# A change to a kernel

A Trainium2 kernel in raw Bass. Each change is traced through the code before it is run; then its result is given, and at the end why.

## The inputs

From the reference program:

~~~python
D_MODEL = 1024
BATCH = 1
SEQ = 256
DEPTH = 2
HEAD_DIM = 64
N_Q_HEADS = 8
N_KV_HEADS = 2
GQA_GROUP = N_Q_HEADS // N_KV_HEADS
ATTN_WIDTH = N_Q_HEADS * HEAD_DIM
KV_WIDTH = N_KV_HEADS * HEAD_DIM
WINDOW = 128
BLOCK = 128
CONV_WIDTH = D_MODEL - ATTN_WIDTH
CONV_KERNEL = 31
IN_PROJ_WIDTH = ATTN_WIDTH + 2 * KV_WIDTH + 2 * CONV_WIDTH
D_FF_DENSE = 2816
N_EXPERTS = 8
TOP_K = 2
D_FF_EXPERT = 3584
N_DENSE = (DEPTH + 1) // 2
N_MOE = DEPTH // 2
NORM_EPS = 1e-6
kernel_name = "hybrid_swa_sink_conformer_moe"
_drawn_inputs = setup_inputs
def setup_inputs(seed: int = 0) -> dict:
    key = jax.random.key(seed)
    ks = jax.random.split(key, 24)
    f32 = jnp.float32
    nrm = lambda k, shape, scale: jax.random.normal(k, shape, f32) * scale
    return {
        "x": nrm(ks[0], (BATCH, SEQ, D_MODEL), 1.0),
        "attn_norm_g": 1.0 + nrm(ks[1], (DEPTH, D_MODEL), 0.02),
        "w_in": nrm(ks[2], (DEPTH, D_MODEL, IN_PROJ_WIDTH), D_MODEL ** -0.5),
        "q_norm_g": 1.0 + nrm(ks[3], (DEPTH, HEAD_DIM), 0.02),
        "k_norm_g": 1.0 + nrm(ks[4], (DEPTH, HEAD_DIM), 0.02),
        "sinks": nrm(ks[5], (DEPTH, N_Q_HEADS), 0.5),
        "conv_w": nrm(ks[6], (DEPTH, CONV_KERNEL, CONV_WIDTH), CONV_KERNEL ** -0.5),
        "conv_b": nrm(ks[7], (DEPTH, CONV_WIDTH), 0.02),
        "conv_ln_g": 1.0 + nrm(ks[8], (DEPTH, CONV_WIDTH), 0.02),
        "conv_ln_b": nrm(ks[9], (DEPTH, CONV_WIDTH), 0.02),
        "w_out": nrm(ks[10], (DEPTH, D_MODEL, D_MODEL), D_MODEL ** -0.5),
        "ffn_norm_g": 1.0 + nrm(ks[11], (DEPTH, D_MODEL), 0.02),
        "dense_w_gate": nrm(ks[12], (N_DENSE, D_MODEL, D_FF_DENSE), D_MODEL ** -0.5),
        "dense_w_up": nrm(ks[13], (N_DENSE, D_MODEL, D_FF_DENSE), D_MODEL ** -0.5),
        "dense_w_down": nrm(ks[14], (N_DENSE, D_FF_DENSE, D_MODEL), D_FF_DENSE ** -0.5),
        "w_router": nrm(ks[15], (N_MOE, D_MODEL, N_EXPERTS), D_MODEL ** -0.5),
        "moe_w_gate": nrm(ks[16], (N_MOE, N_EXPERTS, D_MODEL, D_FF_EXPERT), D_MODEL ** -0.5),
        "moe_w_up": nrm(ks[17], (N_MOE, N_EXPERTS, D_MODEL, D_FF_EXPERT), D_MODEL ** -0.5),
        "moe_w_down": nrm(ks[18], (N_MOE, N_EXPERTS, D_FF_EXPERT, D_MODEL), D_FF_EXPERT ** -0.5),
    }
def setup_inputs(seed=0):
    import zlib
    import numpy as np
    out = dict(_drawn_inputs(seed))
    spreads = {}
    factors = {'q_norm_g': 3.058, 'k_norm_g': 5.324, 'sinks': 2.879}
    for name, (base, spread) in spreads.items():
        noise = np.random.default_rng([zlib.crc32(name.encode()), seed]).standard_normal(out[name].shape)
        drawn = base * np.exp(spread * noise) if base else spread * noise
        out[name] = __import__('jax').numpy.asarray(drawn.astype(out[name].dtype))
    for name, factor in factors.items():
        out[name] = (out[name] * factor).astype(out[name].dtype)
    return out
~~~

## The kernel

This version passes the check below. Parts that the changes do not touch are left out, as marked.

~~~python
from contextlib import ExitStack
import concourse.bass as bass
from concourse import mybir
# ... lines 4 to 9 stand in the diff
P = 128
WINDOW = 128
RAW_RING = 6
PART_RING = 3
SLOT = 2048
TERMS = ((0, 0), (0, 1), (1, 0))
def hybrid_trunk(nc, x, attn_norm_g, w_in, q_norm_g, k_norm_g, sinks, conv_w, conv_b, conv_ln_g,
                 conv_ln_b, w_out, ffn_norm_g, dense_w_gate, dense_w_up, dense_w_down,
                 w_router, moe_w_gate, moe_w_up, moe_w_down, out):
    _, S, D = x.shape
# ... lines 20 to 27 left out
    NE, EFF = moe_w_gate.shape[1], moe_w_gate.shape[3]
    NB = S // P
    KC = D // P
# ... lines 31 to 33 left out
    QUAD = 32
    TG = (TAPS + 3) // 4
    CG = CW // QUAD
# ... lines 37 to 55 left out
    with ExitStack() as ctx:
        def sb(name, shape, dt=F32):
            return ctx.enter_context(nc.sbuf_tensor(name, shape, dt))
        def sem(name):
            return ctx.enter_context(nc.semaphore(name))
# ... lines 61 to 69 left out
        cacc = sb("cacc", [P, CC, S])
        v_sb = sb("v_sb", [P, NB, KVW])
        sc0 = sb("sc0", [P, NH, P + 1])
        work_a = sb("work_a", [P, 3072])
        work_b = sb("work_b", [P, NH * (2 * P + 1)])
        warm = sb("warm", [P, 24])
        row_factor = sb("row_factor", [P, NB, 8])
        ndist = sb("ndist", [P, 2 * P])
# ... lines 78 to 84 stand in the diff
        qkg = sb("qkg", [P, 2, L])
        sink_b = sb("sink_b", [P, L, NH])
        eps_t = sb("eps_t", [P, 1])
        ss = sb("ss", [P, 4, NB])
        rms = sb("rms", [P, 4, NB])
        rstd = sb("rstd", [P, 4, NB])
        ss_half = sb("ss_half", [P, 4, 2])
        qkss = sb("qkss", [P, NB * (NH + NKV)])
        qkr = sb("qkr", [P, NB * (NH + NKV)])
        mx = sb("mx", [P, NB, NH])
        psums = sb("psums", [P, NB, NH])
        pinv = sb("pinv", [P, NB, NH])
        wr = sb("wr", [P, KC, QUAD])
        gcols = sb("gcols", [P, 2 * L * KC])
        iota_c = sb("iota_c", [P, P])
        tok_i = sb("tok_i", [P, NB], I32)
        slot_tok = sb("slot_tok", [P, NE], I32)
        base_e = sb("base_e", [P, NE])
# ... lines 103 to 112 stand in the diff
        exp_e = sb("exp_e", [P, NE])
        list_i = sb("list_i", [P, 2, NB], I32)
        place_a = sb("place_a", [P, NB, NE])
        place_b = sb("place_b", [P, 2, NB, NE])
        place_c = sb("place_c", [P, NE + 1, NE])
        tmp8 = sb("tmp8", [P, 2, NB, NE])
        top_l = sb("top_l", [P, 2, NB])
        top_w = sb("top_w", [P, 2, NB])
# ... lines 121 to 135 left out
        ps = ctx.enter_context(nc.psum_tensor("ps", [P, 8, 512], F32))
# ... lines 137 to 171 left out
        hT_plain = work_a[:, 0:KC * S].rearrange("p (k t) -> p k t", k=KC)
        lgT = work_a[:, 2048:2048 + S]
# ... lines 174 to 208 left out
        pool_consts = sem("pool_consts")
# ... lines 210 to 213 left out
        rms_done = sem("rms_done")
        rstd_done = sem("rstd_done")
        h_done = sem("h_done")
        h_turned = sem("h_turned")
# ... lines 218 to 252 left out
        x_added = sem("x_added")
        silu_done = sem("silu_done")
        prod_done = sem("prod_done")
        act_turned = sem("act_turned")
        act_high_done = sem("act_high_done")
        act_low_done = sem("act_low_done")
        hT_plain_done = sem("hT_plain_done")
        router_scaled = sem("router_scaled")
# ... lines 261 to 266 stand in the diff
        shifted = sem("shifted")
        zdiff_done = sem("zdiff_done")
        onehot_done = sem("onehot_done")
        over_ready = sem("over_ready")
        z_done = sem("z_done")
        counted = sem("counted")
        gathered = sem("gathered")
        tok_ready = sem("tok_ready")
        h_stored = sem("h_stored")
        lgT_ready = sem("lgT_ready")
# ... lines 277 to 317 left out
        def late_turned(j):
            return ps[:, 2 + j, :].rearrange("p (k t) -> p k t", k=2)
# ... lines 320 to 324 left out
        def overflow_passes(eng, n_passes, one_pass, at_end=None):
            with eng.If(n_passes > 0):
# ... lines 327 to 333 left out
                eng.sem_inc(passes_ended, 1)
# ... lines 335 to 341 left out
        def shifted_copy(half, j, g):
            return (hrep[half][QUAD * j:QUAD * (j + 1), :, g, :],
                    hpad[QUAD * g:QUAD * (g + 1), 2 * half:2 * half + 2, j:j + REP])
        block = ctx.enter_context(nc.Block())
        @block.sync
        def _(sp):
            def load(s, src, k, i=None, per=0):
                if s >= RAW_RING:
                    sp.wait_ge(w_low_done, at(i, per, s - RAW_RING + 1))
                if i is not None:
                    sp.sem_inc(slot_claimed, 1)
# ... lines 353 to 406 left out
            def constants():
# ... lines 408 to 415 left out
                sp.dma_start(wr[:, :, 0:NE], w_router.rearrange("o (k p) e -> p (o k) e", p=P)).then_inc(sinks_loaded, 16)
# ... lines 417 to 439 left out
        def _(pool):
            pool.sem_inc(y_free, 1)
            pool.memset(ident[:, :], 0.0).then_inc(ident_ready, 1)
            pool.wait_ge(ident_ready, 1)
            pool.affine_select(out=ident[:, :], in_=ident[:, :], compare_op=ALU.not_equal, fill=1.0, base=0,
                               pattern=[[-1, P]], channel_multiplier=1).then_inc(ident_ready, 1)
            pool.memset(tri[:, :], 1.0).then_inc(pool_consts, 1)
            pool.memset(tri8[:, :, :], 1.0).then_inc(pool_consts, 1)
            pool.iota(iota_c[:, :].bitcast(I32), pattern=[[1, P]], base=1, channel_multiplier=0).then_inc(pool_consts, 1)
            pool.iota(base_ei[:, :], pattern=[[P, NE]], base=0, channel_multiplier=0).then_inc(pool_consts, 1)
            pool.iota(ndist[:, :].bitcast(I32), pattern=[[1, 2 * P]], base=-P, channel_multiplier=-1).then_inc(pool_consts, 1)
            pool.wait_ge(pool_consts, 5)
            pool.affine_select(out=tri[:, :], in_=tri[:, :], compare_op=ALU.is_ge, fill=0.0, base=-1,
                               pattern=[[1, P]], channel_multiplier=-1).then_inc(pool_consts, 1)
            pool.affine_select(out=tri8[:, :, :], in_=tri8[:, :, :], compare_op=ALU.is_ge, fill=0.0, base=-1,
                               pattern=[[1, NE], [-1, NE]], channel_multiplier=0).then_inc(pool_consts, 1)
            pool.tensor_copy(iota_c[:, :], iota_c[:, :].bitcast(I32)).then_inc(pool_consts, 1)
            pool.tensor_copy(base_e[:, :], base_ei[:, :]).then_inc(pool_consts, 1)
            pool.tensor_copy(ndist[:, :], ndist[:, :].bitcast(I32)).then_inc(pool_consts, 1)
            pool.wait_ge(pool_consts, 10)
            pool.affine_select(out=ndist[:, :], in_=ndist[:, :], compare_op=ALU.is_ge, fill=-1e30, base=P,
                               pattern=[[-1, 2 * P]], channel_multiplier=1).then_inc(pool_consts, 1)
            pool.wait_ge(pool_consts, 11)
            pool.affine_select(out=ndist[:, :], in_=ndist[:, :], compare_op=ALU.is_ge, fill=-1e30, base=WINDOW - 1 - P,
                               pattern=[[1, 2 * P]], channel_multiplier=-1).then_inc(pool_consts, 1)
            pool.wait_ge(dve_consts, DVE_CONSTS)
            pool.wait_ge(landed[1], 16)
            for l in range(L):
                for i in range(TG):
                    n = min(4, TAPS - 4 * i)
                    pool.dma_start(tap_rows[CG * i:CG * (i + 1), l, 0:QUAD * n].rearrange("g (j c) -> g j c", j=n),
                                   conv_w[l, 4 * i:4 * i + n, :].rearrange("j (g c) -> g j c", c=QUAD)).then_inc(taps_loaded, 16)
            def conv(l):
# ... lines 473 to 477 left out
                for c in range(CC):
                    if c == 3:
                        pool.wait_ge(qk_ss_done, 2 * l + 1)
                    pool.tensor_tensor(wconv[c], mask[:, :].unsqueeze(1).unsqueeze(1).to_broadcast([P, TG, 4, QUAD]),
                                       taps[:, l, :, c, :].unsqueeze(3).to_broadcast([P, TG, 4, QUAD]), ALU.mult).then_inc(wconv_built, 1)
# ... lines 483 to 489 left out
            def link(ins):
                steps[0] += 1
                ins.then_inc(place_step, 1)
                pool.wait_ge(place_step, steps[0])
# ... lines 494 to 497 left out
            def list_tokens():
                pool.wait_ge(ranked, 1)
                for r in range(2):
                    link(pool.tensor_tensor(tmp8[:, r], selr[:, r], lg[:, :, :], ALU.mult))
                add_up(top_l[:, :, :], tmp8)
                link(pool.tensor_tensor(zt[:, :], top_l[:, 1], top_l[:, 0], ALU.subtract))
                pool.tensor_tensor(zt[:, :], zt[:, :], rstd[:, 3, :], ALU.mult).then_inc(zdiff_done, 1)
                pool.wait_ge(counts_copied, 1)
                link(pool.tensor_scalar(place_a[:, :, :], counts[:, 0:NB, :], float(NE), None, ALU.mult))
                link(pool.tensor_tensor(place_a[:, :, :], place_a[:, :, :], exp_e[:, :].unsqueeze(1).to_broadcast([P, NB, NE]), ALU.add))
                for r in range(2):
                    link(pool.tensor_tensor(place_b[:, r], selr[:, r], place_a[:, :, :], ALU.mult))
# ... lines 510 to 519 left out
            def place():
                link(pool.tensor_scalar(over_f[:, :], counts[:, NB, :], float(P), None, ALU.is_gt))
                link(pool.tensor_copy(over_i[:, :], over_f[:, :]))
                link(pool.tensor_copy(place_c[:, NE, :], over_f[:, :]))
                link(pool.tensor_tensor(place_c[:, 0:NE, :], tri8[:, :, :], over_f[:, :].unsqueeze(1).to_broadcast([P, NE, NE]), ALU.mult))
                add_up(before_f[:, :], place_c)
                pool.tensor_copy(before_i[:, :], before_f[:, :]).then_inc(over_ready, 1)
                link(pool.tensor_scalar(row_d[:, :], before_f[:, 0:NE], float(P), float(P * (NE - 2)), ALU.mult, ALU.add))
                link(pool.tensor_tensor(row_d[:, :], row_d[:, :], base_e[:, :], ALU.subtract))
                base = base_e[:, :].unsqueeze(1).to_broadcast([P, NB, NE])
                link(pool.tensor_tensor(place_a[:, :, :], counts[:, 0:NB, :], base, ALU.add))
                link(pool.tensor_scalar(place_a[:, :, :], place_a[:, :, :], float(-ZERO_ROW), None, ALU.add))
                link(pool.tensor_scalar(not_last[:, :], exp_e[:, :], float(NE - 1), None, ALU.is_lt))
                link(pool.tensor_scalar(place_d[:, :, :], counts[:, 0:NB, :], float(P), None, ALU.is_lt))
                link(pool.tensor_tensor(place_d[:, :, :], place_d[:, :, :], not_last[:, :].unsqueeze(1).to_broadcast([P, NB, NE]), ALU.mult))
                link(pool.tensor_tensor(place_d[:, :, :], place_d[:, :, :], place_a[:, :, :], ALU.mult))
                pick(row_i, place_d)
                link(pool.tensor_tensor(place_a[:, :, :], place_a[:, :, :], row_d[:, :].unsqueeze(1).to_broadcast([P, NB, NE]), ALU.add))
                link(pool.tensor_scalar(place_d[:, :, :], counts[:, 0:NB, :], float(P), None, ALU.is_ge))
                link(pool.tensor_tensor(place_d[:, :, :], place_d[:, :, :], place_a[:, :, :], ALU.mult))
                pick(late_i, place_d)
                for b in range(NB):
                    pool.tensor_scalar(onehot[:, b, NE - 1], iota_c[:, :], possel[:, b, NE - 1:NE], None, ALU.is_equal).then_inc(last_onehot, 1)
            def pick(rows, t):
                for r in range(2):
                    link(pool.tensor_tensor(place_b[:, r], selr[:, r], t[:, :, :], ALU.mult))
                add_up(row_f[:, :, :], place_b)
# ... lines 547 to 552 stand in the diff
            pool.wait_ge(cat_low_done, 4)
            pool.memset(cacc[:, :, :], 0.0).then_inc(pool_consts, 1)
            pool.wait_ge(pool_consts, 13)
            pool.dma_start(y_dram[ZERO_ROW:ZERO_ROW + 1, :], cacc[0:1, :, :].rearrange("p c t -> p (c t)")).then_inc(zeros_stored, 16)
            for m in range(MAX_OVER):
                pool.dma_start(y_dram[(NE - 1 + m) * P:(NE + m) * P, :], cacc[:, :, :].rearrange("p c t -> p (c t)")).then_inc(zeros_stored, 16)
            pool.wait_ge(zeros_stored, 16 * (MAX_OVER + 1))
            pool.iota(tok_i[:, :], pattern=[[P, NB]], base=0, channel_multiplier=1).then_inc(tok_ready, 1)
            pool.wait_ge(tok_ready, 1)
# ... lines 562 to 569 left out
            pool.wait_ge(rstd_done, 1)
            for b in range(NB):
                pool.dma_start(h_dram[b * P:(b + 1) * P, D:D + 8], row_factor[:, b, :]).then_inc(h_stored, 16)
# ... lines 573 to 578 left out
            def store(m, copied):
# ... lines 580 to 582 left out
                pool.sem_inc(y_free, 1)
            def fetch_rows(rows, done, fetched):
                for n, (b, r) in enumerate(ROWS):
                    if done + n:
                        pool.wait_ge(combined, done + n)
                    pool.indirect_dma_start(out=xrows[:, :], out_offset=None, in_=y_dram[:, :],
                                            in_offset=bass.IndirectOffsetOnAxis(ap=rows[:, r, b:b + 1], axis=0)).then_inc(fetched, 16)
# ... lines 590 to 595 left out
            pool.sem_inc(y_free, 1)
# ... lines 597 to 600 left out
        def _(act):
            def high(s, i=None, per=0):
# ... lines 603 to 605 left out
                act.activation(w_part[0][:, s % PART_RING, :], raw[:, s % RAW_RING, :], ACT.Copy).then_inc(w_high_done, 1)
            def turned_high(q, ks):
                for k in ks:
                    act.wait_ge(h_turned, KC // 2 * q + turned_bank(k) + 1)
                    if k % 4 > 1:
                        act.wait_ge(hT_low_done, KC * q + k - 1)
                    act.activation(hT[0][:, k, :], turned(k), ACT.Copy,
                                   scale=gcols[:, GAIN[q] + k:GAIN[q] + k + 1]).then_inc(hT_high_done, 1)
            def opening():
# ... lines 615 to 619 left out
                for n in range(2):
                    part = slice(n * SLOT // 4, (n + 1) * SLOT // 4)
                    act.activation(w_part[0][:, 0, part], raw[:, 0, part], ACT.Copy).then_inc(half_high_done, 1)
                turned_high(0, range(2, KC // 2))
                act.wait_ge(landed[0], 16)
                act.activation(w_part[0][:, 0, SLOT // 2:SLOT], raw[:, 0, SLOT // 2:SLOT], ACT.Copy).then_inc(w_high_done, 1)
                turned_high(0, range(KC // 2, KC))
                act.wait_ge(landed[1], 16)
                act.activation(w_part[0][:, 1, 0:SLOT // 2], raw[:, 1, 0:SLOT // 2], ACT.Copy).then_inc(half_high_done, 1)
                act.activation(w_part[0][:, 1, SLOT // 2:SLOT], raw[:, 1, SLOT // 2:SLOT], ACT.Copy).then_inc(w_high_done, 1)
# ... lines 630 to 632 left out
                for b in range(NB):
                    act.activation(rms[:, 0, b:b + 1], ss[:, 0, b:b + 1], ACT.Sqrt, scale=1.0 / D, bias=eps_t[:, :]).then_inc(rms_done, 1)
            def norm(q, slots, split=True):
# ... lines 636 to 639 left out
                act.activation(rms[:, q, 0:1], ss[:, q, 0:1], ACT.Sqrt, scale=1.0 / D, bias=eps_t[:, :]).then_inc(rms_done, 1)
                if split:
                    turned_high(q, range(KC // 2))
                if not split:
                    for j in range(2):
                        act.wait_ge(h_turned, KC // 2 * q + j + 1)
                        act.activation(hT_plain[:, j:4:2, :], ps[:, j, :].rearrange("p (k t) -> p k t", k=2), ACT.Copy).then_inc(hT_plain_done, 1)
                    for j in range(2):
# ... lines 648 to 662 stand in the diff
                    high(slot)
            def copy_rstd(q):
                act.wait_ge(rstd_spread, q + 1)
                act.activation(row_rstd, ps[:, 7 if q == 1 else 2, 0:S], ACT.Copy).then_inc(rstd_copied, 1)
            def conv_copy(l, c):
                act.wait_ge(conv_done, CC * l + c // 2 * 2 + 2)
                act.activation(cacc[:, c, :], ps[:, CONV_BANK + c // 2, c % 2 * S:(c % 2 + 1) * S], ACT.Identity, bias=pcol[:, 0, l, c:c + 1]).then_inc(conv_copied, 1)
            tables = [0]
# ... lines 671 to 673 left out
            def front(l):
# ... lines 675 to 694 left out
                for t in range(NB):
                    act.activation(q_sq[:, t, :], ps[:, t, :], ACT.Square, scale=rstd[:, 2 * l, t:t + 1]).then_inc(qk_sq_done, 1)
# ... lines 697 to 699 left out
                for t in range(NB):
                    act.activation(k_sq[:, t, :], kv[:, t, 0:KVW], ACT.Square, scale=rstd[:, 2 * l, t:t + 1]).then_inc(qk_sq_done, 1)
                for t in range(NB):
                    act.activation(v_sb[:, t, :], kv[:, t, KVW:2 * KVW], ACT.Copy, scale=rstd[:, 2 * l, t:t + 1]).then_inc(v_done, 1)
# ... lines 704 to 708 left out
                act.activation(kT[:, :, :], ps[:, 3, :].rearrange("p (g t) -> p g t", g=NKV), ACT.Copy, scale=qkg[:, 1, l:l + 1]).then_inc(qkT_done, 1)
                act.wait_ge(qk_turned, 2 * l + 2)
                act.activation(qT[:, :, :], ps[:, 0:2, :].rearrange("p a (j t) -> p (a j) t", j=2), ACT.Copy, scale=qkg[:, 0, l:l + 1]).then_inc(qkT_done, 1)
# ... lines 712 to 723 left out
                def turn_copied(m):
                    act.wait_ge(p_turned, 3 * l + m + 1)
                    bank = PROB_BANK[m]
                    act.activation(pT[:, m, :, :], ps[:, bank:bank + 2, :].rearrange("p a (h q) -> p (a h) q", h=4), ACT.Copy).then_inc(pT_done, 1)
                def attended(t):
                    act.wait_ge(pv_done, NB * l + t + 1)
                    act.activation(cat[0][:, 0:HP, t * P:(t + 1) * P], ps[:, t, :].rearrange("p (j q) -> p j q", j=HP), ACT.Copy).then_inc(cat_high_done, 1)
# ... lines 731 to 748 left out
                for c in range(CC):
                    act.activation(cacc[:, c, :], cacc[:, c, :], ACT.Silu, scale=pcol[:, 1, l, c:c + 1],
                                   bias=pcol[:, 2, l, c:c + 1]).then_inc(silu_c, 1)
                    if c % 2:
                        act.wait_ge(silu_c, CC * l + c + 1)
                        act.activation(cat[0][:, CC + c - 1:CC + c + 1, :], cacc[:, c - 1:c + 1, :], ACT.Copy).then_inc(cat_high_done, 1)
                high(b + 10)
                load_table(ACT.Sqrt)
            def gather_high(i, per, e):
                for j in range(2):
                    act.wait_ge(gathered, at(i, 2 * per, 2 * e + j + 1))
                    act.activation(xg[0][:, 4 * j:4 * j + 4, e % 2, :], ps[:, (3, 6)[j], :].rearrange("p (k c) -> p k c", k=4), ACT.Copy).then_inc(xg_high_done, 1)
            def act_copy(n, k, i, per_n):
                act.wait_ge(act_turned, at(i, per_n, n + k + 1))
                act.activation(act_part[0][:, k % 2, :], ps[:, 2, :], ACT.Copy).then_inc(act_high_done, 1)
            def expert_steps(s, n, e, experts, following, i, pers):
                per_s, per_n, per_e = pers
                for k in range(experts * EG):
# ... lines 767 to 787 left out
                    if i is None and k == LAST_STEP:
                        act.wait_ge(slot_turned, 1)
                        act.activation(slot_of[:, :, :], ps[:, 3, 0:NB * P].rearrange("p (b t) -> p b t", b=NB), ACT.Copy).then_inc(slot_copied, 1)
                    if i is None and last:
                        for hf in range(2):
                            act.wait_ge(y_half, hf + 1)
                            act.activation(y_part[0][:, hf * 512:(hf + 1) * 512], ps[:, 4 + hf, :], ACT.Copy).then_inc(y_high_done, 1)
                    elif k % EG == EG - 1:
# ... lines 796 to 798 left out
                        act.activation(y_sb, ps[:, 4:6, :].rearrange("p a n -> p (a n)"), ACT.Copy).then_inc(y_copied, 1)
# ... lines 800 to 802 left out
            act.sem_inc(y_copied, 1)
# ... lines 804 to 814 left out
            act.activation(act_part[0][:, 0, :], prod_t, ACT.Copy).then_inc(act_high_done, 1)
            high(b + 4)
            for f in range(DG - 1):
                u = f % 2
                t = b + 2 + 3 * f
                high(t + 3)
                act.wait_ge(dense_scaled, f + 2)
                act.activation(silu_t, silu_t, ACT.Silu).then_inc(silu_done, 1)
                high(t + 4)
                act.wait_ge(prod_done, f + 2)
                act.activation(act_part[0][:, 1 - u, :], prod_t, ACT.Copy).then_inc(act_high_done, 1)
                high(t + 5)
            front(1)
# ... lines 828 to 835 stand in the diff
                act.wait_ge(first_gathered, 2 * (k // 4) + k % 2 + 1)
                if k % 4 > 1:
                    act.wait_ge(first_low_done, k - 1)
                act.activation(xg[0][:, k, 0, :], first_rows(k), ACT.Copy, scale=gcols[:, GAIN[3] + k:GAIN[3] + k + 1]).then_inc(first_high_done, 1)
            act.wait_ge(first_high_done, KC)
            act.sem_inc(xg_high_done, 2)
            act.wait_ge(zdiff_done, 1)
            act.activation(zt[:, :], zt[:, :], ACT.Exp).then_inc(z_done, 1)
# ... lines 844 to 862 left out
        def _(dve):
            steps = [0]
            def link(ins):
                steps[0] += 1
                ins.then_inc(dve_step, 1)
                dve.wait_ge(dve_step, steps[0])
            def low(s, i=None, per=0):
                dve.wait_ge(w_high_done, at(i, per, s + 1))
                r, q = s % RAW_RING, s % PART_RING
                dve.tensor_tensor(w_part[1][:, q, :], raw[:, r, :], w_part[0][:, q, :], ALU.subtract).then_inc(w_low_done, 1)
            def low_half(s, n):
                dve.wait_ge(w_high_done, s + 1)
                part = slice(n * SLOT // 2, (n + 1) * SLOT // 2)
                dve.tensor_tensor(w_part[1][:, s % PART_RING, part], raw[:, s % RAW_RING, part], w_part[0][:, s % PART_RING, part],
                                  ALU.subtract).then_inc((second_half_low, w_low_done)[n], 1)
            def turned_low(q, ks):
                for k in ks:
                    dve.wait_ge(hT_high_done, KC * q + k + 1)
                    dve.scalar_tensor_tensor(out=hT[1][:, k, :], in0=turned(k), scalar=gcols[:, GAIN[q] + k:GAIN[q] + k + 1],
                                             in1=hT[0][:, k, :], op0=ALU.mult, op1=ALU.subtract).then_inc(hT_low_done, 1)
            def spread(q):
                for b in range(NB):
                    dve.wait_ge(rms_done, 2 * q + b + 1)
                    link(dve.reciprocal(rstd[:, q, b:b + 1], rms[:, q, b:b + 1]))
                    dve.tensor_scalar(diag[:, b, :], ident[:, :], rstd[:, q, b:b + 1], None, ALU.mult).then_inc(diag_done, 1)
            def by_row_rstd(out_, in_):
                return dve.tensor_tensor(out_, in_, row_rstd.unsqueeze(1).to_broadcast([P, 2, S]), ALU.mult)
            HALVES = [(0, slice(0, D)), (1, slice(0, D // 2)), (1, slice(D // 2, D))]
            def add_rows(q, n):
# ... lines 892 to 899 left out
                if q == 2:
                    dve.scalar_tensor_tensor(out=xr[:, b, cols], in0=y, scalar=rstd[:, 1, b:b + 1], in1=xr[:, b, cols],
# ... lines 902 to 904 left out
            def opening():
# ... lines 906 to 908 left out
                for n in range(2):
                    part = slice(n * SLOT // 4, (n + 1) * SLOT // 4)
                    dve.wait_ge(half_high_done, n + 1)
                    dve.tensor_tensor(w_part[1][:, 0, part], raw[:, 0, part], w_part[0][:, 0, part], ALU.subtract).then_inc(half_low_done, 1)
                turned_low(0, range(2, KC // 2))
                dve.wait_ge(w_high_done, 1)
                dve.tensor_tensor(w_part[1][:, 0, SLOT // 2:SLOT], raw[:, 0, SLOT // 2:SLOT], w_part[0][:, 0, SLOT // 2:SLOT], ALU.subtract).then_inc(w_low_done, 1)
                turned_low(0, range(KC // 2, KC))
                dve.wait_ge(half_high_done, 3)
                dve.tensor_tensor(w_part[1][:, 1, 0:SLOT // 2], raw[:, 1, 0:SLOT // 2], w_part[0][:, 1, 0:SLOT // 2], ALU.subtract).then_inc(second_half_low, 1)
# ... lines 919 to 926 left out
                low_half(s, 0)
                spread(q)
                low_half(s, 1)
                low(s + 1)
            def norm_for_routing():
                add_rows(3, 0)
                add_rows(3, 1)
                low(S_MOE + 1)
# ... lines 935 to 944 stand in the diff
                dve.scalar_tensor_tensor(out=xrows[:, :], in0=xrows[:, :], scalar=fetched_rows[:, D:D + 1],
                                         in1=gnorm[:, 1, :], op0=ALU.mult, op1=ALU.mult).then_inc(rows_scaled, 1)
            def scale_rows(n):
                for b, cols in HALVES[n:n + 1]:
                    dve.scalar_tensor_tensor(out=h_td[:, b, cols], in0=xr[:, b, cols], scalar=rstd[:, 3, b:b + 1],
                                             in1=gnorm[:, 1, cols], op0=ALU.mult, op1=ALU.mult).then_inc(h_done, 1)
            def bias_and_max(l, t):
                n = P * (t + 1)
                dve.wait_ge(pool_consts, 12)
# ... lines 954 to 964 left out
            def normalise(l, t):
                n = P * (t + 1)
                dve.wait_ge(exp_done, NH * (NB * l + t + 1))
                link(dve.reciprocal(pinv[:, t, :], psums[:, t, :]))
                dve.tensor_tensor(scores[t][:, :, 0:n], scores[t][:, :, 0:n],
                                  pinv[:, t, :].unsqueeze(2).to_broadcast([P, NH, n]), ALU.mult).then_inc(probs_done, 1)
            def front(l):
# ... lines 972 to 1011 left out
                link(dve.reciprocal(qkr[:, :], qkr[:, :]))
                link(dve.tensor_tensor(qkr_b, qkr_b, rstd[:, 2 * l, :].unsqueeze(2).to_broadcast([P, NB, NH + NKV]), ALU.mult))
                kr = qkr_b[:, :, NH:].unsqueeze(3).to_broadcast([P, NB, NKV, HD])
# ... lines 1015 to 1017 left out
                dve.tensor_tensor(q_n.rearrange("p b (h d) -> p b h d", d=HD), ps[:, 0:2, :].rearrange("p b (h d) -> p b h d", d=HD),
                                  qkr_b[:, :, 0:NH].unsqueeze(3).to_broadcast([P, NB, NH, HD]), ALU.mult).then_inc(qk_ready, 1)
# ... lines 1020 to 1029 left out
                def attended_low(t):
                    dve.wait_ge(cat_high_done, 4 * l + t + 1)
                    dve.tensor_tensor(cat[1][:, 0:HP, t * P:(t + 1) * P], ps[:, t, :].rearrange("p (j q) -> p j q", j=HP),
                                      cat[0][:, 0:HP, t * P:(t + 1) * P], ALU.subtract).then_inc(cat_low_done, 1)
# ... lines 1034 to 1037 left out
                dve.tensor_tensor(cacc[:, :, :], cacc[:, :, :], ps[:, 2, 0:S].unsqueeze(1).to_broadcast([P, CC, S]), ALU.subtract).then_inc(ln_step, 1)
                dve.wait_ge(ln_sq_done, l + 1)
                dve.tensor_reduce(ln_total[1], ln_sq.rearrange("p c t -> p t c"), AX.X, ALU.add).then_inc(ln_added, 1)
                attended_low(1)
                dve.wait_ge(ln_sd_done, l + 1)
                link(dve.reciprocal(ln_r, ln_sd))
                dve.tensor_tensor(cacc[:, :, :], cacc[:, :, :], ln_r.unsqueeze(1).to_broadcast([P, CC, S]), ALU.mult).then_inc(ln_step, 1)
                for c in range(0, CC, 2):
                    dve.wait_ge(cat_high_done, 4 * l + 3 + c // 2)
                    dve.tensor_tensor(cat[1][:, CC + c:CC + c + 2, :], cacc[:, c:c + 2, :], cat[0][:, CC + c:CC + c + 2, :], ALU.subtract).then_inc(cat_low_done, 1)
# ... lines 1048 to 1071 stand in the diff
            def first_low():
                for k in range(KC):
                    dve.wait_ge(first_high_done, k + 1)
                    dve.scalar_tensor_tensor(out=xg[1][:, k, 0, :], in0=first_rows(k), scalar=gcols[:, GAIN[3] + k:GAIN[3] + k + 1],
                                             in1=xg[0][:, k, 0, :], op0=ALU.mult, op1=ALU.subtract).then_inc(first_low_done, 1)
                dve.wait_ge(first_low_done, KC)
                dve.sem_inc(xg_low_done, 2)
            def weigh():
                dve.wait_ge(z_done, 1)
                link(dve.tensor_scalar(den[:, :], zt[:, :], 1.0, None, ALU.add))
                link(dve.reciprocal(top_w[:, 0], den[:, :]))
                link(dve.tensor_tensor(top_w[:, 1], zt[:, :], top_w[:, 0], ALU.mult))
                link(dve.tensor_tensor(last_t[:, :, :], selr[:, :, :, NE - 1], top_w[:, :, :], ALU.mult))
# ... lines 1085 to 1092 left out
            def gather_low(i, per, e):
                for j in range(2):
                    dve.wait_ge(xg_high_done, at(i, 2 * per, 2 * e + j + 1))
                    dst = xg[1][:, 4 * j:4 * j + 4, e % 2, :]
                    dve.tensor_tensor(dst, ps[:, (3, 6)[j], :].rearrange("p (k c) -> p k c", k=4),
                                      xg[0][:, 4 * j:4 * j + 4, e % 2, :], ALU.subtract).then_inc(xg_low_done, 1)
            def y_low(hf):
                dve.wait_ge(y_high_done, hf + 1)
                dve.tensor_tensor(y_part[1][:, hf * 512:(hf + 1) * 512], ps[:, 4 + hf, :],
                                  y_part[0][:, hf * 512:(hf + 1) * 512], ALU.subtract).then_inc(y_low_done, 1)
# ... lines 1103 to 1106 left out
            def act_low(n, k, i, per_n):
                dve.wait_ge(act_high_done, at(i, per_n, DG + n + k + 1))
                dve.tensor_tensor(act_part[1][:, k % 2, :], ps[:, 2, :], act_part[0][:, k % 2, :], ALU.subtract).then_inc(act_low_done, 1)
# ... lines 1110 to 1152 left out
            dve.memset(wr[:, :, :], 0.0).then_inc(dve_consts, 1)
            dve.memset(ones[:, :], 1.0).then_inc(dve_consts, 1)
# ... lines 1155 to 1157 left out
            dve.memset(tap_rows[3 * QUAD:4 * QUAD, :, 3 * QUAD:4 * QUAD], 0.0).then_inc(dve_consts, 1)
            dve.memset(zero_r[:, :].bitcast(F32), 0.0).then_inc(dve_consts, 1)
            dve.wait_ge(ident_ready, 2)
            dve.tensor_reduce(mask[:, :], ident[:, :].rearrange("p (j c) -> p c j", c=QUAD), AX.X, ALU.add).then_inc(prm_ready, 1)
# ... lines 1162 to 1173 left out
            dve.tensor_tensor(act_part[1][:, 0, :], prod_t, act_part[0][:, 0, :], ALU.subtract).then_inc(act_low_done, 1)
            low(b + 4)
            for f in range(DG - 1):
# ... lines 1177 to 1187 left out
                dve.tensor_tensor(act_part[1][:, 1 - u, :], prod_t, act_part[0][:, 1 - u, :], ALU.subtract).then_inc(act_low_done, 1)
# ... lines 1189 to 1203 left out
            def one_pass(e, m):
                dve.tensor_scalar(pos[:, :, :], possel[:, :, :], -float(P), None, ALU.add).then_inc(shifted, 1)
                dve.wait_ge(shifted, m + 1)
                for b in range(NB):
                    dve.tensor_tensor(onehot[:, b], iota_c[:, :].unsqueeze(1).to_broadcast([P, NE, P]),
                                      pos[:, b, :].unsqueeze(2).to_broadcast([P, NE, P]), ALU.is_equal).then_inc(onehot_done, 1)
# ... lines 1210 to 1224 left out
        def _(pe):
            def mm(out_, lhsT, rhs, start, stop=False):
                return pe.matmul(out_, lhsT, rhs, start=start, stop=stop, skip_group_check=True)
            def terms(out_, tokens, tidx, weights, widx, start, stop, weights_move=True):
                for n, (a, w) in enumerate(TERMS):
# ... lines 1230 to 1232 left out
                    last = mm(out_, lhsT, rhs, start and n == 0, stop and n == 2)
# ... lines 1234 to 1241 left out
            def turn(b, ks):
                for j in ks:
                    for bank in range(2):
                        for k in (4 * j + bank, 4 * j + bank + 2):
                            last = pe.transpose(turned(k)[:, b * P:(b + 1) * P], xr[:, b, k * P:(k + 1) * P], ident[:, :])
                        if b == NB - 1:
                            last.then_inc(h_turned, 1)
# ... lines 1249 to 1253 left out
            def turn_rest(q):
                pe.wait_ge(x_added, 3 * (q - 1) + 3)
                turn(1, (1,))
            def spread_rstd(q):
                pe.wait_ge(diag_done, NB * (q + 1))
                for b in range(NB):
                    last = mm(ps[:, 7 if q == 1 else 2, b * P:(b + 1) * P], ones[:, :], diag[:, b, :], True, True)
                last.then_inc(rstd_spread, 1)
            def first_slots(q, s, outs):
                for m in range(2):
                    w = [part_slot(n, s + m, 8) for n in range(2)]
                    for ks in (range(KC // 2), range(KC // 2, KC)):
# ... lines 1266 to 1271 left out
                        for k in ks:
# ... lines 1273 to 1276 left out
                            if q and m == 0 and k == 3:
                                turn_rest(q)
# ... lines 1279 to 1284 left out
            def front(l):
# ... lines 1286 to 1334 left out
                for t in range(NB):
# ... lines 1336 to 1339 left out
                    for h in range(NH):
                        r, m = h % 2, head_place(h)
                        o = ps[:, T1_BANK[m // per_bank] if t else 2 + m // per_bank, (m % per_bank) * n:(m % per_bank + 1) * n]
                        last = mm(o, qT[r * HD:(r + 1) * HD, h // 2, t * P:(t + 1) * P], kT[r * HD:(r + 1) * HD, h // (NH // NKV), 0:n], True, True)
                    last.then_inc(scored, 1)
                def conv_chunk(c):
# ... lines 1346 to 1351 left out
                    for i in range(TG):
                        for g in range(4):
                            last = mm(ps[QUAD * g:QUAD * (g + 1), CONV_BANK + c // 2, c % 2 * S:(c % 2 + 1) * S], wconv[c][:, i, g, :],
# ... lines 1355 to 1362 left out
                def attend(t):
                    pe.wait_ge(pT_done, 3 * l + (1, 3)[t])
                    for g in range(NKV):
                        for r in range(2):
                            h0 = g * (NH // NKV) + r
                            o = ps[r * HD:(r + 1) * HD, t, 2 * g * P:(2 * g + 2) * P]
                            for kb in range(t + 1):
                                last = mm(o, v_sb[:, kb, g * HD:(g + 1) * HD], pT[:, t + kb, h0:h0 + 3:2, :], kb == 0, kb == t)
# ... lines 1371 to 1381 left out
                mm(ps[:, 2, 0:S], mean_w[:, :], ln_total[0], True, True).then_inc(ln_sum, 1)
# ... lines 1383 to 1401 left out
                mm(ps[:, 3, 0:S], mean_w[:, :], ln_total[1], True, True).then_inc(ln_sum, 1)
# ... lines 1403 to 1417 left out
            def dense_down(s, u, start, stop):
# ... lines 1419 to 1421 left out
                    if stop and (t, f, hf) == (1, 1, 1):
                        turn_early(2)
                    last = terms(ps[:, 4 + 2 * t + hf, :], a, (slice(None), f, slice(t * P, (t + 1) * P)), w, (slice(None), f, slice(hf * 512, (hf + 1) * 512)),
                                 start and f == 0, stop and f == 1)
                    if stop and (t, f, hf) == (0, 1, 1):
                        last.then_inc(block0_projected, 1)
                    if stop and (t, f, hf) == (1, 1, 0):
                        last.then_inc(half_projected, 1)
# ... lines 1430 to 1437 stand in the diff
            def gather(i, per, e, e_reg):
                for j in range(2):
                    for k in range(4):
                        for b in range(NB):
                            last = mm(ps[:, (3, 6)[j], k * P:(k + 1) * P], h_td[:, b, (4 * j + k) * P:(4 * j + k + 1) * P],
                                      onehot[:, b, e_reg, :], k == 0 and b == 0, b == 1)
                    last.then_inc(gathered, 1)
            def turn_rows(i, per, e):
# ... lines 1446 to 1464 left out
            def down_and_scatter(t, a):
                def scatter(hf, b):
                    if b == 0:
                        pe.wait_ge(y_low_done, hf + 1)
                    mm(ps[:, 2 * hf + b, :], slot_of[:, b, :], y_part[0][:, hf * 512:(hf + 1) * 512], True)
                    mm(ps[:, 2 * hf + b, :], slot_of[:, b, :], y_part[1][:, hf * 512:(hf + 1) * 512], False, True).then_inc(scattered, 1)
# ... lines 1471 to 1483 left out
                pe.sem_inc(w_used, 2)
                pe.sem_inc(y_copied, 1)
# ... lines 1486 to 1525 left out
            def idle(n):
                for _ in range(n):
                    mm(ps[:, 7, 0:2 * P], ones[:, :], ones[:, :].unsqueeze(1).to_broadcast([P, 2, P]), True, True)
# ... lines 1529 to 1542 left out
            for f in range(DG - 1):
                dense_gate_up(b + 2 + 3 * f, 1 - f % 2)
                pe.wait_ge(act_low_done, f + 1)
                if f == 0:
                    pe.wait_ge(rstd_copied, 2)
                    for bank in range(4, 8):
                        mm(ps[:, bank, 0:P], zero_r[:, :], zero_r[:, :], True)
                dense_down(b + 4 + 3 * f, f % 2, False, False)
            pe.wait_ge(act_low_done, DG)
            dense_down(S_FRONT[1] - 1, 0, False, True)
            front(1)
# ... lines 1554 to 1586 stand in the diff
            gate_up(S_MOE + 4, 0, None, 0, ms=(0,))
            pe.wait_ge(prod_done, DG + 1)
            turn_act()
            gate_up(S_MOE + 4, 0, None, 0, ms=(1,))
            expert_steps(S_MOE + 4, 0, 0, NE, False, None, (0, 0, 0))
            def one_pass(e, m):
                pe.wait_ge(combined, 8)
                pe.wait_ge(onehot_done, at(m, 2, 4))
# ... lines 1595 to 1619 left out
~~~

## The check

Each version is built for the chip and then run in the instruction-level simulator with its race detector on. The run must end, and the outputs must be finite and agree with the reference within bounds. A version can fail by a data race, a semaphore race, a deadlock, NaN or inf, wrong values, a read of memory that it has not written, or a refusal by the build. The simulator fills memory that was never written with NaN and refuses most reads of bytes that still belong to an earlier tile. The race detector takes semaphore waits and drains, with what follows from them, as order. Queue order serves between TensorE's matmuls and transposes, except in the row-tile case below; on another engine it does not order a compute instruction's write after an earlier compute instruction's read, whatever the distance. It also counts as data races, when nothing orders them, two engines on one PSUM bank and 32-partition quadrant, reads included; two matmuls from different row tiles of one tiling mode into one bank and quadrant; and two Pool instructions in which different Q7 cores both read or both write the same 16 partitions, the cores being counted from each operand's start partition. A wait on an engine's compute instruction covers its earlier compute instructions. Most reads of SBUF or PSUM bytes last written under another tensor's name are refused, padding included.

## Change 1, to the kernel above

~~~diff
--- before.py
+++ after.py
@@ -4,6 +4,7 @@
 F32 = mybir.dt.float32
 F32R = mybir.dt.float32r
 I32 = mybir.dt.int32
+BF16 = mybir.dt.bfloat16
 ALU = mybir.AluOpType
 ACT = mybir.ActivationFunctionType
 AX = mybir.AxisListType
@@ -78,7 +79,9 @@
         ident = sb("ident", [P, P])
         ones = sb("ones", [P, P])
         mean_w = sb("mean_w", [P, P])
-        tri = sb("tri", [P, P])
+        tri = sb("tri", [P, P], BF16)
+        ones_b = sb("ones_b", [P, P], BF16)
+        tie8 = sb("tie8", [P, NE, NE])
         pcol = sb("pcol", [P, 3, L, CC])
         taps = sb("taps", [P, L, TG, CC, 4])
         mask = sb("mask", [P, QUAD])
@@ -103,10 +106,10 @@
         base_ei = sb("base_ei", [P, NE], I32)
         tri8 = sb("tri8", [P, NE, NE])
         lg = sb("lg", [P, NB, NE])
-        cmp_a = sb("cmp_a", [P, NB, NE, 2 * NE])
+        cmp_a = sb("cmp_a", [P, NB, NE, NE])
         rank = sb("rank", [P, NB, NE])
         selr = sb("selr", [P, 2, NB, NE])
-        sel = sb("sel", [P, NB, NE])
+        sel = sb("sel", [P, NB, NE], BF16)
         possel = sb("possel", [P, NB, NE])
         pos = sb("pos", [P, NB, NE])
         counts = sb("counts", [P, NB + 1, NE])
@@ -261,6 +264,8 @@
         first_high_done = sem("first_high_done")
         first_low_done = sem("first_low_done")
         first_gathered = sem("first_gathered")
+        rank_tiles = sem("rank_tiles")
+        logits_copied = sem("logits_copied")
         ranked = sem("ranked")
         routed = sem("routed")
         sel_done = sem("sel_done")
@@ -547,6 +552,8 @@
                 link(pool.tensor_scalar(row_f[:, :, :], row_f[:, :, :], float(ZERO_ROW), None, ALU.add))
                 link(pool.tensor_copy(rows[:, :, :], row_f[:, :, :]))
             conv(0)
+            pool.memset(ones_b[:, :], 1.0).then_inc(rank_tiles, 1)
+            pool.tensor_scalar(tie8[:, :, :], tri8[:, :, :], -(2.0 ** -126), None, ALU.mult).then_inc(rank_tiles, 1)
             pool.wait_ge(sinks_loaded, 16 * 3)
             pool.wait_ge(gain_ready, 1)
             pool.tensor_tensor(wr[:, :, 0:NE], wr[:, :, 0:NE], gcols[:, GAIN[3]:GAIN[3] + KC].unsqueeze(2).to_broadcast([P, KC, NE]), ALU.mult).then_inc(router_scaled, 1)
@@ -648,15 +655,17 @@
                         act.activation(hT_plain[:, 4 + j:8:2, 0:P], late_turned(j)[:, :, 0:P], ACT.Copy).then_inc(hT_plain_done, 1)
                 act.wait_ge(x_added, 3 * (q - 1) + 2)
                 act.activation(h_td[:, 1, 0:D // 2], xr[:, 1, 0:D // 2], ACT.Square, accum_out=ss[:, q, 1:2]).then_inc(sq_done, 1)
+                if not split:
+                    act.wait_ge(h_turned, KC // 2 * q + 3)
+                    act.activation(hT_plain[:, 4:8:2, P:S], late_turned(0)[:, :, P:S], ACT.Copy).then_inc(hT_plain_done, 1)
+                    act.wait_ge(routed, 1)
+                    act.activation(lgT, ps[:, 4, 0:S], ACT.Copy).then_inc(lgT_ready, 1)
                 act.wait_ge(sq_done, done + 2)
                 act.activation(ss_half[:, q, 0:1], ss[:, q, 1:2], ACT.Identity, scale=1.0 / D, bias=eps_t[:, :]).then_inc(sq_done, 1)
                 if split:
                     turned_high(q, range(KC // 2, KC))
                 act.wait_ge(x_added, 3 * (q - 1) + 3)
                 act.activation(h_td[:, 1, D // 2:D], xr[:, 1, D // 2:D], ACT.Square, accum_out=ss_half[:, q, 1:2]).then_inc(sq_done, 1)
-                if not split:
-                    act.wait_ge(h_turned, KC // 2 * q + 3)
-                    act.activation(hT_plain[:, 4:8:2, P:S], late_turned(0)[:, :, P:S], ACT.Copy).then_inc(hT_plain_done, 1)
                 act.wait_ge(sq_done, done + 4)
                 act.activation(rms[:, q, 1:2], ss_half[:, q, 1:2], ACT.Sqrt, scale=1.0 / D, bias=ss_half[:, q, 0:1]).then_inc(rms_done, 1)
                 for slot in slots:
@@ -828,8 +837,6 @@
             for j in range(2):
                 high(S_MOE + j)
             norm(3, (), split=False)
-            act.wait_ge(routed, 1)
-            act.activation(lgT, ps[:, 4, 0:S], ACT.Copy).then_inc(lgT_ready, 1)
             high(S_MOE + 2)
             load_table(ACT.Exp)
             for k in range(KC):
@@ -935,10 +942,8 @@
                 add_rows(3, 2)
                 dve.wait_ge(h_turned, KC // 2 * 3 + 4)
                 dve.tensor_copy(hT_plain[:, 5:8:2, P:S], late_turned(1)[:, :, P:S]).then_inc(hT_plain_done, 1)
-                for b in range(NB):
-                    dve.wait_ge(rms_done, 6 + b + 1)
-                    link(dve.reciprocal(rstd[:, 3, b:b + 1], rms[:, 3, b:b + 1]))
-                dve.tensor_copy(row_factor[:, :, :], rstd[:, 3, :].unsqueeze(2).to_broadcast([P, NB, 8])).then_inc(rstd_done, 1)
+                dve.wait_ge(rms_done, 7)
+                link(dve.reciprocal(rstd[:, 3, 0:1], rms[:, 3, 0:1]))
             def scale_fetched(e):
                 dve.wait_ge(gain_loaded, 16)
                 dve.wait_ge(rows_read, 16 * e)
@@ -1048,24 +1053,29 @@
                 low(b + 10)
             def route():
                 dve.wait_ge(summed, 1)
-                link(dve.tensor_copy(lg[:, :, :], ps[:, 5, 0:NB * NE].rearrange("p (b e) -> p b e", b=NB)))
-                mine = lg[:, :, :].unsqueeze(3).to_broadcast([P, NB, NE, NE])
-                other = lg[:, :, :].unsqueeze(2).to_broadcast([P, NB, NE, NE])
-                link(dve.tensor_tensor(cmp_a[:, :, :, NE:2 * NE], other, mine, ALU.is_equal))
-                dve.tensor_tensor(cmp_a[:, :, :, 0:NE], other, mine, ALU.is_gt)
-                link(dve.tensor_tensor(cmp_a[:, :, :, NE:2 * NE], cmp_a[:, :, :, NE:2 * NE], tri8[:, :, :].unsqueeze(1).to_broadcast([P, NB, NE, NE]), ALU.mult))
+                dve.wait_ge(rank_tiles, 2)
+                logits = ps[:, 5, 0:NB * NE].rearrange("p (b e) -> p b e", b=NB)
+                mine = logits.unsqueeze(3).to_broadcast([P, NB, NE, NE])
+                other = logits.unsqueeze(2).to_broadcast([P, NB, NE, NE])
+                link(dve.tensor_tensor(cmp_a[:, :, :, :], other, mine, ALU.subtract))
+                link(dve.tensor_tensor(cmp_a[:, :, :, :], cmp_a[:, :, :, :], tie8[:, :, :].unsqueeze(1).to_broadcast([P, NB, NE, NE]), ALU.is_gt))
                 link(dve.tensor_reduce(rank[:, :, :], cmp_a[:, :, :, :], AX.X, ALU.add))
-                link(dve.tensor_scalar(sel[:, :, :], rank[:, :, :], 2.0, None, ALU.is_lt))
-                dve.sem_inc(sel_done, 1)
-                for r in range(2):
-                    link(dve.tensor_scalar(selr[:, r], rank[:, :, :], float(r), None, ALU.is_equal))
-                dve.sem_inc(ranked, 1)
+                dve.tensor_scalar(sel[:, :, :], rank[:, :, :], 2.0, None, ALU.is_lt).then_inc(sel_done, 1)
+                dve.tensor_copy(lg[:, :, :], logits).then_inc(logits_copied, 1)
+                dve.wait_ge(rms_done, 8)
+                link(dve.reciprocal(rstd[:, 3, 1:2], rms[:, 3, 1:2]))
                 dve.wait_ge(counted, 1)
+                dve.wait_ge(sel_done, 1)
                 link(dve.scalar_tensor_tensor(out=possel[:, :, :], in0=ps[:, 4, 0:NB * NE].rearrange("p (b e) -> p b e", b=NB), scalar=1.0,
                                               in1=sel[:, :, :], op0=ALU.add, op1=ALU.mult))
                 for b in range(NB):
                     dve.scalar_tensor_tensor(out=onehot[:, b, 0], in0=iota_c[:, :], scalar=possel[:, b, 0:1],
                                              in1=rstd[:, 3, b:b + 1].to_broadcast([P, P]), op0=ALU.is_equal, op1=ALU.mult).then_inc(onehot_done, 1)
+                for r in range(2):
+                    link(dve.tensor_scalar(selr[:, r], rank[:, :, :], float(r), None, ALU.is_equal))
+                dve.wait_ge(logits_copied, 1)
+                dve.sem_inc(ranked, 1)
+                dve.tensor_copy(row_factor[:, :, :], rstd[:, 3, :].unsqueeze(2).to_broadcast([P, NB, 8])).then_inc(rstd_done, 1)
                 dve.wait_ge(counted, 2)
                 dve.tensor_copy(counts[:, 0:NB, :], ps[:, 4, 0:NB * NE].rearrange("p (b e) -> p b e", b=NB))
                 dve.tensor_copy(counts[:, NB, :], ps[:, 7, 0:NE]).then_inc(counts_copied, 1)
@@ -1430,8 +1440,12 @@
                 last.then_inc(w_used, 1)
             def gather_first():
                 for n in range(4):
-                    for k in (4 * (n // 2) + n % 2, 4 * (n // 2) + n % 2 + 2):
-                        for b in range(NB):
+                    for b in range(NB):
+                        if n == 0:
+                            pe.wait_ge(onehot_done, b + 1)
+                        if n == 3:
+                            pe.wait_ge(logits_copied, 1)
+                        for k in (4 * (n // 2) + n % 2, 4 * (n // 2) + n % 2 + 2):
                             last = mm(first_rows(k), xr[:, b, k * P:(k + 1) * P], onehot[:, b, 0, :], k % 4 < 2 and b == 0, b == 1)
                     last.then_inc(first_gathered, 1)
                 pe.sem_inc(gathered, 2)
@@ -1554,33 +1568,35 @@
             def fill(n, bank):
                 for _ in range(n):
                     mm(ps[:, bank, :], zero_r[:, :], w_part[0][:, S_MOE % PART_RING, 0:512], True, True)
-            def router(i):
-                pe.wait_ge(hT_plain_done, 4 * i + 2)
+            def router(i, rows):
                 for g in range(4):
-                    last = mm(ps[QUAD * g:QUAD * (g + 1), 4, 0:S], wr[:, 4 * i + g, :], hT_plain[:, 4 * i + g, :], i == 0, i == 1)
+                    last = mm(ps[QUAD * g:QUAD * (g + 1), 4, 0:rows], wr[:, 4 * i + g, :], hT_plain[:, 4 * i + g, 0:rows], i == 0, i == 1)
                 return last
             pe.wait_ge(router_scaled, 1)
             pe.wait_ge(w_low_done, S_MOE + 1)
-            router(0)
+            pe.wait_ge(hT_plain_done, 2)
+            router(0, S)
+            turn_rest(3)
             pe.wait_ge(hT_plain_done, 4)
-            turn_rest(3)
-            fill(2, 7)
-            router(1).then_inc(routed, 1)
-            fill(3, 7)
+            router(1, P).then_inc(routed, 1)
+            fill(1, 7)
+            pe.wait_ge(hT_plain_done, 6)
+            for k in range(4, KC):
+                mm(ps[:, 5, NE:2 * NE], hT_plain[:, k, P:S], wr[:, k, 0:NE], k == 4)
             pe.wait_ge(lgT_ready, 1)
             for t in range(NB):
-                last = mm(ps[:, 5, t * NE:(t + 1) * NE], lgT[:, t * P:(t + 1) * P], mask[:, 0:NE], True, True)
+                last = mm(ps[:, 5, t * NE:(t + 1) * NE], lgT[:, t * P:(t + 1) * P], mask[:, 0:NE], False, True)
             last.then_inc(summed, 1)
-            fill(7, 7)
+            fill(5, 7)
+            pe.wait_ge(pool_consts, 12)
+            pe.wait_ge(rank_tiles, 1)
             pe.wait_ge(sel_done, 1)
-            pe.wait_ge(pool_consts, 12)
             mm(ps[:, 4, 0:NE], tri[:, :], sel[:, 0, :], True, True)
             mm(ps[:, 4, NE:2 * NE], tri[:, :], sel[:, 1, :], False)
-            mm(ps[:, 4, NE:2 * NE], ones[:, :], sel[:, 0, :], False, True).then_inc(counted, 1)
-            mm(ps[:, 7, 0:NE], ones[:, :], sel[:, 0, :], True)
-            mm(ps[:, 7, 0:NE], ones[:, :], sel[:, 1, :], False, True).then_inc(counted, 1)
-            fill(3, 0)
-            pe.wait_ge(onehot_done, 2)
+            mm(ps[:, 4, NE:2 * NE], ones_b[:, :], sel[:, 0, :], False, True).then_inc(counted, 1)
+            mm(ps[:, 7, 0:NE], ones_b[:, :], sel[:, 0, :], True)
+            mm(ps[:, 7, 0:NE], ones_b[:, :], sel[:, 1, :], False, True).then_inc(counted, 1)
+            fill(2, 0)
             gather_first()
             gate_up(S_MOE, 0, None, 0, arriving=True)
             pe.wait_ge(silu_done, DG + 1)
~~~

### Trace

1. Hunks in order.
- Adds `BF16`.
- `tri` becomes bf16; new `ones_b` (bf16) and `tie8` [P,8,8].
- `cmp_a` halves its last axis; `sel` becomes bf16.
- New semaphores `rank_tiles`, `logits_copied`.
- Pool writes `ones_b` and `tie8` after `conv(0)`.
- ACT `norm(3)`: the `hT_plain` copy of `late_turned(0)` columns P:S and the `lgT` copy move before the last Square.
- ACT main: the old `routed` wait and `lgT` copy go.
- DVE `norm_for_routing`: only `rstd[:,3,0:1]` remains; `row_factor` moves.
- DVE `route`: compares logits straight from bank 5, with a changed order of `sel`, `lg`, `selr`, `rstd`.
- PE `gather_first`: waits per block, loops swapped.
- PE router section: `turn_rest(3)` precedes `wait_ge(hT_plain_done, 4)`; block 1's second half is multiplied into bank 5; bf16 count matmuls.

2. Small tiles. `tri8` keeps 1 where e - o - 1 >= 0, that is o < e. `tie8` is -2^-126 there and -0.0 elsewhere. For a tie with o < e, 0 > -2^-126 is true; otherwise 0 > -0.0 is false. The tie rule survives. 0/1 values and sums to 256 are exact with bf16 operands into fp32 PSUM. Both operands of each count matmul are now bf16. `cmp_a` shape [P,2,8,8] matches both broadcasts. The growth is about 0.25 KiB plus 0.25 KiB per partition, offset by the shrunk `cmp_a` and `tri`.

3. New names. `ones_b` is written by `pool.memset` and `tie8` by `pool.tensor_scalar`, each raising `rank_tiles`. DVE waits for 2 before reading `tie8`. PE waits for 1, and PE also waits `sel_done`, raised by DVE after its own wait for 2. `ones_b` is therefore ordered before PE reads it.

4. Bank 5. PE writes `ps[:, 5, NE:2 * NE]` for k = 4..7 with start only at k = 4. The bank's bits clear, and columns 8..15 are set. Then t = 0 with start False meets clear bits on columns 0..7 and overwrites; t = 1 adds onto columns 8..15. Bank 4 columns P:S hold only the i = 0 half, so block 1's two halves sum correctly. This count is sound.

5. `hT_plain_done` by hand. ACT's first loop over j raises it to 1 and 2, after `h_turned` 13 and 14. ACT's second loop, `hT_plain[:, 4 + j:8:2, 0:P]` from `late_turned(j)[:, :, 0:P]`, raises 3 and 4; it reads banks 2 and 3 and has no wait inside. Later ACT copies `late_turned(0)` P:S after `h_turned` 15, and DVE copies `late_turned(1)` P:S after `h_turned` 16. The total is 6.

6. What holds `turn_rest(3)` back? Before: `router(0)` waited 2, then `wait_ge(hT_plain_done, 4)`, then `turn_rest(3)`. After: wait 2, `router(0, S)`, `turn_rest(3)`, and only then the wait for 4. Inside it, `pe.wait_ge(x_added, 9)` and then `turn(1, (1,))` transpose k = 4, 6 and then 5, 7 of block 1. Consumers read those results from `late_turned(0)` and `late_turned(1)`, so the writes go to banks 2 and 3, columns P:S of each k, all four quadrants.

7. Can that meet ACT's reads 3 and 4? At `hT_plain_done` = 2 ACT has just finished the first two copies, and its reads of banks 2 and 3 come next. The other wait, `x_added` 9, comes from DVE `add_rows(3, 2)`. DVE reaches it after `low(S_MOE + 1)`, whose wait is on `high(S_MOE + 1)`, issued by ACT before `norm(3)`. The rest of the waits in `add_rows` are in lines left out; no printed line ties them to ACT's late copies. The columns differ (0:P against P:S), but the Trainium skill's PSUM page states that a TensorE write and a ScalarE read of one bank and quadrant collide even at disjoint columns. This is an unordered pair on bank 2, and again on bank 3.

8. The same move harms the wait for 4. DVE's increment needs only `h_turned` 16, which `turn_rest(3)` now gives before PE waits for 4. So 4 can be met by ACT's third copy plus DVE's, with ACT's fourth still open; `router(1, P)` would then read `hT_plain[:, 5]` and `[:, 7]` too early. This is a semaphore race, met after the bank conflict of step 7.

9. Deadlock in the moved ACT copy? ACT waits `h_turned` 15 and then `routed`. PE gives `h_turned` without any later ACT work, and `routed` needs only `hT_plain_done` 4. `summed` needs `lgT_ready` and count 6, and DVE raises its copy before `rms_done` 7. No cycle appears.

10. `route` operands. `dve.tensor_tensor(cmp_a[:, :, :, :], other, mine, ALU.subtract)` takes both tensors from `ps` bank 5. The Trainium skill's PSUM page states that VectorE may take at most one tensor input from PSUM and that a second is read as zeros with no error. On the chip each difference would be the other logit alone, so ranks and routing would be wrong. Whether the build refuses this or the simulator models it is not settled by printed code.

11. Remaining order on DVE. `sel` is read after `sel_done` 1; `lg` is covered by `logits_copied` before `ranked`; `rstd[:, 3, 1:2]` is linked before `onehot` and `row_factor`; `selr` is linked before `ranked`. `gather_first` waits `onehot_done` b + 1 at n = 0, once per block, matching the two increments in order. Its bank reuse against `lg` waits `logits_copied` at n = 3.

12. Weighing. The bank conflict of step 7 precedes the ambiguous wait of step 8 and the routing values of step 10. It rests on a removed ordering, not on timing luck, as far as printed waits show. A build refusal over the two PSUM inputs would come earlier but is uncertain. The expected failure is a data race between PE's `turn_rest(3)` and ACT's late copies in banks 2 and 3.

Verdict before the run: it fails with a data race (chance of passing: 5 in 100).

### Result

The version was refused by the build.

~~~text
AssertionError: tensor_tensor: in0 and in1 cannot both be in PSUM; an instruction reads at most one non-scalar input from PSUM (copy one to SBUF first)
  line 1633, in kernel: hybrid_trunk(nc, *args)
  line 869, in hybrid_trunk: @block.vector
  line 1204, in _: route()
  line 1060, in route: link(dve.tensor_tensor(cmp_a[:, :, :, :], other, mine, ALU.subtract))
~~~

## Trying a fix

Step 10 found it: line 1060's `ALU.subtract` takes `in0` and `in1` from `ps` bank 5. One logits operand needs SBUF; copying into `lg` first serves both. Steps 7 and 8 name the remaining fault, `turn_rest(3)` ahead of count 4, so its wait returns in front.

~~~diff
--- before.py
+++ after.py
@@ -1056,11 +1056,12 @@
                 dve.wait_ge(rank_tiles, 2)
                 logits = ps[:, 5, 0:NB * NE].rearrange("p (b e) -> p b e", b=NB)
-                mine = logits.unsqueeze(3).to_broadcast([P, NB, NE, NE])
-                other = logits.unsqueeze(2).to_broadcast([P, NB, NE, NE])
+                dve.tensor_copy(lg[:, :, :], logits).then_inc(logits_copied, 1)
+                dve.wait_ge(logits_copied, 1)
+                mine = lg[:, :, :].unsqueeze(3).to_broadcast([P, NB, NE, NE])
+                other = lg[:, :, :].unsqueeze(2).to_broadcast([P, NB, NE, NE])
                 link(dve.tensor_tensor(cmp_a[:, :, :, :], other, mine, ALU.subtract))
                 link(dve.tensor_tensor(cmp_a[:, :, :, :], cmp_a[:, :, :, :], tie8[:, :, :].unsqueeze(1).to_broadcast([P, NB, NE, NE]), ALU.is_gt))
                 link(dve.tensor_reduce(rank[:, :, :], cmp_a[:, :, :, :], AX.X, ALU.add))
                 dve.tensor_scalar(sel[:, :, :], rank[:, :, :], 2.0, None, ALU.is_lt).then_inc(sel_done, 1)
-                dve.tensor_copy(lg[:, :, :], logits).then_inc(logits_copied, 1)
                 dve.wait_ge(rms_done, 8)
                 link(dve.reciprocal(rstd[:, 3, 1:2], rms[:, 3, 1:2]))
@@ -1074,5 +1075,4 @@
                 for r in range(2):
                     link(dve.tensor_scalar(selr[:, r], rank[:, :, :], float(r), None, ALU.is_equal))
-                dve.wait_ge(logits_copied, 1)
                 dve.sem_inc(ranked, 1)
                 dve.tensor_copy(row_factor[:, :, :], rstd[:, 3, :].unsqueeze(2).to_broadcast([P, NB, 8])).then_inc(rstd_done, 1)
@@ -1577,6 +1577,6 @@
             pe.wait_ge(hT_plain_done, 2)
             router(0, S)
+            pe.wait_ge(hT_plain_done, 4)
             turn_rest(3)
-            pe.wait_ge(hT_plain_done, 4)
             router(1, P).then_inc(routed, 1)
             fill(1, 7)
~~~

The subtraction then reads only `lg`, after its counted copy, and the copy stays the sole reader of the logits in bank 5. Count 4 can come only from ACT's four copies, since the fifth and DVE's follow `turn_rest(3)`. The tie rule and bf16 counts look sound. The main risk is a left-out DVE line that uses `rstd[:, 3, 1:2]` or overwrites `h_td` before `route` waits for `rms_done` 8. Chance of passing: 77 in 100.

The patched version passed the check.

The pass confirms that `route` builds and runs with the subtraction fed from `lg`, in the simulator and not on a chip. The patch cures the refusal. It gives up comparing straight from bank 5, and the overlap of `turn_rest(3)` with ACT's late copies. No run tested that second move alone: "the remaining fault" is firmer than its basis, since whether those pairs were unordered rests partly on left-out waits in `add_rows`.

## Why change 1 failed

The deciding rule is that a VectorE instruction may take at most one tensor input from PSUM; the Trainium skill's PSUM page states it, and the build enforces it. A broadcast view is still a tensor input and does not become a `[P, 1]` scalar. Before the change, `dve.tensor_copy` filled `lg` in SBUF first and both views were taken of `lg`, so the copy alone read the bank.

The trace in hindsight. Step 10 found the line and the rule, then called the refusal "not settled by printed code", and step 12 ranked a race above it. That took it as the less likely outcome that the build would refuse an operand pair which a stated hardware rule forbids. The check lists "a refusal by the build" among its failures, and the build comes before the run in the simulator.

Steps 7 and 8 stand as reading, but no run showed either fault: the failing version was never simulated. The patched version puts the wait for 4 back before `turn_rest(3)`, so all four ACT copies are finished before its writes and DVE's copy cannot yet have counted.

Step 2 gave no net: the printed shapes shrink by 288 bytes per partition.

To carry over. When a change drops a PSUM-to-SBUF copy and lets a VectorE two-input instruction read the bank directly, trace every view back to its tensor and count the non-scalar PSUM inputs. A second one is a build refusal here, and ranks before any race.
